# A change to a kernel

A Trainium2 kernel in raw Bass. Each change is traced through the code before it is run; then its result is given, and at the end why.

## The inputs

From the reference program:

~~~python
D_MODEL = 2048
BATCH = 1
SEQ = 256
DEPTH = 1
DEC_BATCH = 8
DEC_SEQ = 4
PAST_LEN = 256
PAGE_SIZE = 128
RW_HEADS = 16
RW_HEAD = 64
RW_WIDTH = RW_HEADS * RW_HEAD
D_DECAY_LORA = 96
D_AAA_LORA = 96
D_GATE_LORA = 128
RW_COLS = 3 * RW_WIDTH + D_DECAY_LORA + D_AAA_LORA + D_GATE_LORA
GN_EPS = 64e-5
ATT_HEADS = 8
KV_HEADS = 2
HEAD_DIM = 128
ATT_WIDTH = ATT_HEADS * HEAD_DIM
KV_WIDTH = KV_HEADS * HEAD_DIM
IDX_HEADS = 16
IDX_DIM = 64
IDX_W_SCALE = (IDX_HEADS * IDX_DIM) ** -0.5
TOPK_MAX = 256
Q_BLOCK = 128
ROPE_THETA = 10000.0
ATT_COLS = ATT_WIDTH + 2 * KV_WIDTH + IDX_HEADS * IDX_DIM + IDX_DIM + IDX_HEADS
GATE_COLS = 2 * D_MODEL
IN_COLS = RW_COLS + ATT_COLS + GATE_COLS
D_FF = 5632
CONV_W = 3
RMS_EPS = 1e-6
kernel_name = "rwkv7_dsa_gated_hybrid_step"
~~~

The reference program's inputs, by name, type and shape:

~~~text
x_prompt: float32 [1, 256, 2048]
x_sample: float32 [8, 4, 2048]
cache_k: float32 [1, 20, 128, 2, 128]
cache_v: float32 [1, 20, 128, 2, 128]
cache_kidx: float32 [1, 20, 128, 64]
state_wkv: float32 [1, 8, 16, 64, 64]
state_shift: float32 [1, 8, 3392]
state_conv: float32 [1, 8, 2, 5632]
page_table: int32 [8, 2]
norm1: float32 [1, 2048]
w_in: float32 [1, 2048, 10128]
rw_mu: float32 [1, 3392]
rw_w0: float32 [1, 1024]
rw_w2: float32 [1, 96, 1024]
rw_a0: float32 [1, 1024]
rw_a2: float32 [1, 96, 1024]
rw_g2: float32 [1, 128, 1024]
rw_k_k: float32 [1, 1024]
rw_k_a: float32 [1, 1024]
rw_r_k: float32 [1, 1024]
rw_lnx_w: float32 [1, 1024]
rw_lnx_b: float32 [1, 1024]
p_rw: float32 [1, 1024, 2048]
p_att: float32 [1, 1024, 2048]
w_o: float32 [1, 2048, 2048]
norm2: float32 [1, 2048]
w_up: float32 [1, 2048, 11264]
conv_w: float32 [1, 3, 5632]
conv_b: float32 [1, 5632]
w_down: float32 [1, 5632, 2048]
norm_f: float32 [2048]
~~~

## The kernel

This version passes the check below. Parts that the changes do not touch are left out, as marked.

~~~python
from contextlib import ExitStack
import numpy as np
import concourse.bass as bass
from concourse import mybir
F32 = mybir.dt.float32
F32R = mybir.dt.float32r
I32 = mybir.dt.int32
ALU = mybir.AluOpType
ACT = mybir.ActivationFunctionType
AX = mybir.AxisListType
P = 128
D_MODEL = 2048
SEQ = 256
DB, DS = 8, 4
NS = DB * DS
# ... lines 16 to 18 left out
HEADS_RW, HD = 16, 64
RW_WIDTH = HEADS_RW * HD
# ... lines 21 to 32 left out
KT = D_MODEL // P
FT = D_FF // P
RW_T = 27
ATT_T = 21
PAIRS = RW_WIDTH // P
E = 1 + SEQ + DB * (1 + DS)
TE = E - 1
T_LW, T_LA, T_LG = 24, 25, 26
# ... lines 41 to 43 left out
CH = 64
BL = 32
# ... lines 46 to 56 left out
U_GATE = U_IN + RW_T + ATT_T
# ... lines 58 to 61 left out
def constants():
# ... lines 63 to 69 left out
    c["head_ones"] = blk(HD)
# ... lines 71 to 77 left out
    c["m_ab"] = np.concatenate([packed(up), packed(upi)], 1)
# ... lines 79 to 89 left out
    both = slice(0, 2 * NS)
# ... lines 91 to 98 left out
    pick = np.zeros((P, 2, 2, NS))
    for x in range(2):
        for r in range(2):
            for g in range(4):
                for t in range(DS):
                    pick[BL * g + 16 * x + DS * g + t, x, r, 16 * r + DS * g + t] = 1.0
    c["pick"] = pick.reshape(P, -1)
# ... lines 106 to 149 left out
for _i, _t in enumerate(ROPE_TILES[:-1]):
# ... lines 151 to 155 left out
ATT_STEPS = [("sample", 0), (0, 0), (0, 1), (1, 0), (1, 1), ("sample", 1)]
PAIR_STEPS = 16
TOKEN_TILES = (0, P, N - P)
UP_STEPS = 6
O_QUARTERS = (8, 12, 0, 4)
# ... lines 161 to 168 stand in the diff
PR_MUR, PR_MUK, PR_MUV, PR_A0H, PR_KK, PR_KA, PR_RK, PR_LW, PR_LB, NPRM = range(10)
class Steps:
    def __init__(self, eng, sem):
        self.eng, self.sem, self.n, self.base = eng, sem, 0, 0
    def mark(self, ins):
# ... lines 174 to 195 left out
def spread(x, axis, shape):
    return x.unsqueeze(axis).broadcast_to(shape)
def build(nc, a, o):
# ... lines 199 to 216 left out
    LMU = m("lora_mu", [P, 3])
# ... lines 218 to 220 left out
    WRAW = m("w_raw", [P, 2, KT, P])
# ... lines 222 to 232 left out
    COLS = m("cols", [P, RW_T + ATT_T, E])
    AC = m("att_consts", [P, ATT_C.shape[1]])
    SHP = m("shift_prev", [P, RW_T, DB])
    SHO = m("shift_out", [P, RW_T, 1 + DB])
# ... lines 237 to 252 left out
    RELU = m("relu", [P, 2, 2 * SEQ + 16])
# ... lines 254 to 258 left out
    m = region(big + (4 * (RW_T + 8) * E + 31) // 32 * 32)
# ... lines 260 to 263 left out
    RKV = m("rkv", [P, 3, N])
# ... lines 265 to 285 left out
    MRB = m("mat_rb", [P, 4, CH])
# ... lines 287 to 306 left out
    ST = m("state", [P, NCH, HD])
    UVM = m("uv_by_request", [P, 2, DB // 2 * HD])
    LORA = m("lora", [P, 3, P])
    SIN = m("state_s", [P, DB, HD])
    MBKS = m("mat_bk_s", [2 * NS, 2, 2 * NS])
    SPR = m("state_prod", [P, 2, P])
# ... lines 313 to 355 left out
    eye_ch, m_ab, eye_bl, m16u, m32u = (cst(x) for x in ("eye_ch", "m_ab", "eye_bl", "m16u", "m32u"))
# ... lines 357 to 359 left out
    pick = cst("pick").rearrange("p (x r n) -> p x r n", x=2, r=2)
    tri_s = cst("small")[:, 3 * NS:3 * NS + 5 * DB]
    ms_req = cst("small", 2 * NS)[:, 3 * NS + 5 * DB:3 * NS + 6 * DB]
    h_spill = nc.dram_tensor("h_spill", [P, KT * N], F32, kind="Internal").ap()
    with ExitStack() as ctx:
        BK = [ctx.enter_context(nc.psum_tensor(f"bank{i}", [P, 512], F32)) for i in range(8)]
        sems = {}
        def sem(name):
            if name not in sems:
                sems[name] = ctx.enter_context(nc.semaphore(name))
            return sems[name]
        block = ctx.enter_context(nc.Block())
        mm, tr = nc.tensor.matmul, nc.tensor.transpose
        actv = nc.scalar.activation
        V = nc.vector
# ... lines 375 to 389 left out
                              rows_of(a["cache_v"][bass.ds(page, 1), g])).then_inc(sem(landed), 16)
        @block.sync
        def _(sp):
            sp.dma_start(NORMS[:], a["norms"]).then_inc(sem("norms_in"), 16)
            def load_x(t0, t1, landed):
# ... lines 395 to 402 stand in the diff
            load_x(12, 16, "x_in3")
            def load(n, slot, src, kt=KT):
                sp.wait_ge(sem("w_split"), n - 1)
                dst = WRAW[:, slot, 0:kt, :].rearrange("p k c -> p (k c)")
                sp.dma_start(dst, src).then_inc(sem(f"w_in{slot}"), 16)
                if isinstance(n, int) and n == 2:
                    sp.dma_start(MC[:], a["main_c"]).then_inc(sem("main_c_in"), 16)
            def section(name, u0, count, per, kt=KT):
                src = a[name].rearrange("(g j) p f -> g j p f", j=per)
                def body(g):
                    for j in range(per):
                        one = src[g, j] if isinstance(g, int) else rows_of(src[bass.ds(g, 1), j])
                        load(g * per + (u0 + j), j % 2, one, kt)
                if u0 == 0:
                    for n in range(2, per):
                        load(n, n % 2, src[0, n], kt)
                    with sp.Fori(1, LATE_CACHE_GROUP) as g:
                        body(g)
                    sp.wait_ge(sem("ptab_in"), 16)
                    page = 0
                    for n in range(LATE_CACHE_GROUP * per, count):
                        load(n, n % 2, src[n // per, n % per], kt)
                        if n == LATE_CACHE_GROUP * per:
                            sp.wait_ge(sem("pv"), 1)
                        for _ in range(2 - n % 2):
                            if page < 8:
                                load_kv(sp, 4 + page // 2, page % 2, "kv_in1")
                                page += 1
                    return
                with sp.Fori(0, count // per) as g:
                    body(g)
            section("w_in", U_IN, RW_T + ATT_T, 4)
# ... lines 435 to 439 left out
            sp.wait_ge(sem("att_out"), 16 * 3)
            sp.wait_ge(sem("shift_moved"), 32)
            sp.wait_ge(sem("sout_done"), 16 * PAIRS)
            sp.wait_ge(sem("stout_done"), 16 * PAIRS)
            sp.wait_ge(sem("out_done"), 16 * (1 + len(Y_PARTS)))
# ... lines 445 to 455 left out
        def split_lo(eng, n, slot, kt=KT):
            eng.wait_ge(sem("w_hi"), n + 1)
            eng.tensor_tensor(WLO[:, slot, 0:kt], WRAW[:, slot, 0:kt], WHI[:, slot, 0:kt].bitcast(F32),
# ... lines 459 to 461 left out
        def split_part(dve, n, slot, part):
            if part == 0:
                dve.wait_ge(sem("w_hi"), n + 1)
            k = slice(4 * part, 4 * part + 4)
            ins = dve.tensor_tensor(WLO[:, slot, k], WRAW[:, slot, k], WHI[:, slot, k].bitcast(F32), ALU.subtract)
            if part == 3:
                ins.then_inc(sem("w_split"), 1)
        def split_hi(act, n, slot, kt=KT):
            act.wait_ge(sem(f"w_in{slot}"), unit_landed(n, slot))
            if n_ge2(n):
                act.wait_ge(sem("unit_done"), n - 1)
            actv(WHI[:, slot, 0:kt], WRAW[:, slot, 0:kt], ACT.Copy).then_inc(sem("w_hi"), 3 if isinstance(n, int) and n == 2 else 1)
# ... lines 474 to 476 left out
        def _(pe):
# ... lines 478 to 482 left out
            def last_sum(k, total, squares):
                pe.wait_ge(sem("norm_sq_used"), KT * k + KT - 1)
                mm(BK[2][:, 0:N], mean_ones, total[:], start=True, stop=False, skip_group_check=True)
                pe.wait_ge(sem("norm_sq"), KT * (k + 1))
                mm(BK[2][:, 0:N], mean_ones, squares[:, (KT - 1) % 2, :], start=False, stop=True,
                   skip_group_check=True).then_inc(sem("norm_sq_used"), 1)
            def blocks(n, slot, ks, out, rhs, first=True, last=True, k_from=0, split_from=None):
                for k in ks:
# ... lines 491 to 493 left out
                    mm(out, wl, hi, start=first and k == ks[0], stop=False, skip_group_check=True)
                    mm(out, w, lo, start=False, stop=False, skip_group_check=True)
                    ins = mm(out, w, hi, start=False, stop=last and k == ks[-1], skip_group_check=True)
                return ins
            def first_units():
                for s in range(4):
                    slot = s % 2
                    for u in range(FIRST):
# ... lines 502 to 506 left out
                        for k in range(4):
# ... lines 508 to 511 left out
                            mm(out, wl, hi, start=t == 0, stop=False, skip_group_check=True)
                            mm(out, w, lo, start=False, stop=False, skip_group_check=True)
                            ins = mm(out, w, hi, start=False, stop=t == KT - 1, skip_group_check=True)
# ... lines 515 to 524 left out
            def index_weights():
                for qt in range(2):
                    ins = tr(BK[4][:, qt * P:(qt + 1) * P], COLS[:, T_LW, 1 + qt * P:1 + (qt + 1) * P], ident)
                mm(BK[5][:, 0:NS], acst("sel_head"), samples(COLS[:, T_LW, 1 + SEQ:E], 5), start=True,
                   stop=True).then_inc(sem("wi_rows"), 1)
            for n in range(FIRST, FIRST_COLS):
# ... lines 531 to 533 left out
                for q in range(4):
                    if n == SWAP + 1:
                        pe.wait_ge(sem("x_split"), KT + q + 1)
                    ins = blocks(n, n % 2, range(4 * q, 4 * q + 4), BK[n % 2][:, 0:N], XN, q == 0, q == 3)
                    if n == SWAP and q < 3:
                        ins.then_inc(sem("x_used"), 1)
                    if q == 3:
                        ins.then_inc(sem("unit_done"), 1)
# ... lines 542 to 548 stand in the diff
                while count and made[0] < FIRST_COLS * KT:
                    j, k = divmod(made[0], KT)
                    todo = min(count, KT - k)
                    n = FIRST_COLS + j
                    if k == 0:
# ... lines 554 to 560 left out
            fill_cols(FILL_ROPE)
            pe.wait_ge(sem("roped"), len(ROPE_TILES))
            pe.wait_ge(sem("ki_in"), 16 * 2 * 2 * DB)
            for c in range(4):
# ... lines 565 to 578 left out
                fill_cols(FILL_REQUESTS)
# ... lines 580 to 582 left out
            fill_cols(FILL_TOPK_S)
            for n, (qt, heads) in enumerate(DOT_STEPS, 4):
                pe.wait_ge(sem("relu"), n - 1)
                keys = (qt + 1) * P
                for x, i in enumerate(heads):
# ... lines 588 to 592 left out
                fill_cols(FILL_DOTS[n - 4])
# ... lines 594 to 599 left out
            fill_cols(FILL_TOPK)
            def sample_scores(half):
# ... lines 602 to 604 left out
                mm(BK[7][:, 0:KEYS_S], acst("sel_query", NS)[:, half * P:(half + 1) * P], BIASS[:], start=True, stop=False,
                   skip_group_check=True)
                for g in range(KVH):
                    for b in range(4):
                        q = QZ[:, g, b].rearrange("p h t -> p (h t)")
                        mm(BK[7][32 * b:32 * b + 32, 0:PAST], q, KC[:, b, g, :], start=False, stop=False, skip_group_check=True)
                    for b in range(4):
                        q = QZ[:, g, b].rearrange("p h t -> p (h t)")
                        c0 = SEQ + DS * (4 * half + b)
                        ins = mm(BK[7][32 * b:32 * b + 32, PAST:KEYS_S], q, COLS[:, T_K + g, c0:c0 + DS], start=False,
                                 stop=g == 1, skip_group_check=True)
# ... lines 616 to 624 left out
            def sample_step(n, half):
# ... lines 626 to 638 left out
                for kc in range(2):
                    for b in range(4):
                        c0 = kc * P + 32 * b
                        mm(BK[6][32 * b:32 * b + 32, 0:KVH * HDIM], PRT[:, c0:c0 + 32], VC[:, b, kc, :], start=kc == 0, stop=False,
                           skip_group_check=True)
                for b in range(4):
                    c0 = 2 * P + 32 * b
                    ins = mm(BK[6][32 * b:32 * b + 32, 0:KVH * HDIM], PRT[0:DS, c0:c0 + 32], VNEW[:, b, :], start=False, stop=True,
                             skip_group_check=True)
# ... lines 648 to 686 left out
            fill_cols(FILL_SAMPLE)
            for n, (kind, which) in enumerate(ATT_STEPS):
# ... lines 689 to 698 left out
            halves = [slice(0, 64), slice(64, 128)]
            def lora_za(v):
# ... lines 701 to 704 left out
                lw = COLS[:, T_LW]
                for tt, t0 in enumerate(TOKEN_TILES):
# ... lines 707 to 709 left out
            def lora_g(v):
                mm(BK[7][:, 0:N], LORA[:, 2, :], COLS[:, T_LG, 0:N], start=True, stop=True).then_inc(sem("g_mm"), 1)
# ... lines 712 to 724 left out
            def pair(it, last=False):
                pos = [0]
                def fill(count):
                    while count:
                        j, k = divmod(pos[0], KT)
                        todo = min(count, KT - k)
                        n = it * 4 + (U_GATE + j)
                        if k == 0:
                            pe.wait_ge(sem("w_split"), n + 1)
                            pe.wait_ge(sem("unit_out"), n - 1)
                        if last and j == 3:
                            for i in range(k, k + todo):
                                ins = blocks(n, j % 2, [O_QUARTERS[i // 4] + i % 4], BK[j % 2][:, 0:N], XN, i == 0, i + 1 == KT)
                                if i % 4 == 3 and i + 1 < KT:
                                    ins.then_inc(sem("x_used"), 1)
                        else:
                            ins = blocks(n, j % 2, range(k, k + todo), BK[j % 2][:, 0:N], XN, k == 0, k + todo == KT)
                        if k + todo == KT:
                            ins.then_inc(sem("unit_done"), 1)
# ... lines 744 to 750 stand in the diff
                        ins = tr(BK[2 + tt][:, w * P:(w + 1) * P], src[:, tt * P:(tt + 1) * P], ident)
                ins.then_inc(sem("tok_mm"), 1)
                chunks = [(tt, par) for tt in range(2) for par in range(2)]
                for tt, par in chunks:
                    for b in range(2):
                        c0, q = (2 * tt + par) * CH + b * BL, slice((2 * par + b) * BL, (2 * par + b + 1) * BL)
                        for e, h in enumerate(halves):
                            mm(BK[5 + e][q, tt * P:tt * P + BL], BT[h, c0:c0 + BL], AR[h, 0, c0:c0 + BL], start=True, stop=True)
                for tt, par in chunks:
                    c0 = (2 * tt + par) * CH
                    for e, h in enumerate(halves):
                        mm(BK[5 + e][halves[par], tt * P + CH:(tt + 1) * P], BT[h, c0:c0 + CH], AR[h, 1, c0:c0 + CH],
                           start=True, stop=True)
                for tt, par in chunks:
                    c0 = (2 * tt + par) * CH
                    for e, h in enumerate(halves):
                        ins = mm(BK[5 + e][halves[par], SEQ + tt * P:SEQ + (tt + 1) * P], KTL[h, c0:c0 + CH],
# ... lines 768 to 771 left out
                for tt, par in chunks:
                    c0 = (2 * tt + par) * CH
                    for e, h in enumerate(halves):
                        mm(BK[(4, 7)[e]][halves[par], tt * BL:(tt + 1) * BL], AR[h, 0, c0:c0 + CH], BT[h, c0:c0 + BL],
                           start=True, stop=True)
                for e, h in enumerate(halves):
                    both = BKS[h].rearrange("p x n -> p (x n)")
                    mm(BK[(4, 7)[e]][0:2 * NS, P:P + 2 * NS], both, ARS[h].rearrange("p r x n -> p x r n"), start=True, stop=True)
                pe.wait_ge(sem("v_twice"), v)
# ... lines 781 to 787 stand in the diff
                    for u in range(4):
                        for q in quads:
                            ins = mm(BK[bank][q, u * w:(u + 1) * w], lhs[q, u], rhs[q, u], start=True, stop=True)
                    ins.then_inc(sem("inv_mm"), 1)
                U, T = UT[:, :, 0, :], UT[:, :, 1, :]
# ... lines 793 to 796 left out
                fill(3)
                pe.wait_ge(sem("inv_l"), v * 8 - 7)
                settle(pe)
                blockwise(3, L2, UT, True)
                fill(3)
                pe.wait_ge(sem("inv_l"), v * 8 - 6)
                settle(pe)
                blockwise(2, L1, UT, True)
                fill(3)
                pe.wait_ge(sem("inv_l"), v * 8 - 5)
# ... lines 807 to 814 left out
                for r in range(2):
                    for g, q in enumerate(quads):
                        for e, h in enumerate(halves):
                            mm(BK[(4, 7)[e]][q, 256 + r * HD:256 + (r + 1) * HD], ARS[h, r].rearrange("p x n -> p (x n)"), SIN[h, 4 * r + g, :],
                               start=True, stop=True)
                for tt in range(2):
                    for e in range(2):
                        for r in halves:
                            mm(BK[4][r, (2 * tt + e) * CH:(2 * tt + e + 1) * CH], MK[r, 2 * e + tt, 0:CH],
                               TOK[r, tt, 2, e * HD:(e + 1) * HD], start=True, stop=True)
                def grown(banks, part, tt, lhs, rhs, e, par, start=False):
                    c0 = part * P + tt * CH
                    return mm(BK[banks[par]][halves[e], c0:c0 + CH], lhs, rhs, start=start, stop=False, skip_group_check=True)
                grow, read = (6, 7), (4, 3)
                for tt in range(2):
                    for e in range(2):
                        for par, r in enumerate(halves):
                            ins = grown(grow, 0, tt, TOK[r, tt, 1, e * HD:(e + 1) * HD], TOK[r, tt, 2, e * HD:(e + 1) * HD], e, par,
                                        tt == 0)
                ins.then_inc(sem("m1_mm"), 1)
                fill(3)
                for merge in range(2):
                    pe.wait_ge(sem("inv_l"), v * 8 - 4 + merge * 2)
# ... lines 838 to 846 left out
                    if merge == 0:
# ... lines 848 to 852 left out
                        for e in range(2):
                            mm(BK[5][0:NS, 256 + e * 64:320 + e * 64], MBKS[NS:2 * NS, e, 0:NS],
                               TOKS[NS:2 * NS, 1, e * HD:(e + 1) * HD], start=e == 0, stop=False, skip_group_check=True)
                        for r in range(2):
                            ins = mm(BK[5][0:NS, 256:384], pick[:, 0, r], SPR[:, r, :], start=False, stop=r == 1,
                                     skip_group_check=True)
                        ins.then_inc(sem("rhs_s_mm"), 1)
                    fill(3)
                    pe.wait_ge(sem("inv_u"), v * 2 - 1 + merge)
                    pe.wait_ge(sem("inv_l"), v * 8 - 3 + merge * 2)
# ... lines 863 to 878 left out
                    fill(3)
                pe.wait_ge(sem("m1"), v)
                pe.wait_ge(sem("inv_l"), v * 8)
                settle(pe)
                for tt in range(2):
                    for e in range(2):
                        for r in halves:
                            ins = mm(BK[2 + tt][r, e * P:(e + 1) * P], TT[r, 2 * e + tt], TOK[r, tt, 1:4:2, e * HD:(e + 1) * HD],
                                     start=True, stop=True)
                ins.then_inc(sem("wu_mm"), 1)
                pe.wait_ge(sem("uv_s"), v)
                settle(pe)
                for e, h in enumerate(halves):
# ... lines 892 to 898 stand in the diff
                settle(pe)
                for tt in range(2):
                    for e in range(2):
                        for par, r in enumerate(halves):
                            grown(grow, 0, tt, TOK[r, tt, 0, e * HD:(e + 1) * HD], WU[r, 0, 2 * e + tt, :], e, par)
                later = [(tt, e, par) for tt, par in ((0, 1), (1, 0), (1, 1)) for e in range(2)]
                for tt, e, par in later:
                    r = halves[par]
                    ins = grown(grow, 1, tt, WU[r, 1, 2 * e + tt, :], TOK[r, tt, 0, e * HD:(e + 1) * HD], e, par)
                ins.then_inc(sem("map_mm"), 1)
                for tt in range(2):
                    for e in range(2):
                        for par, r in enumerate(halves):
                            grown(read, 0, tt, TOK[r, tt, 2, e * HD:(e + 1) * HD], MK[r, 2 * e + tt, CH:2 * CH], e, par, tt == 0)
                for tt in range(2):
                    for e in range(2):
                        for par, r in enumerate(halves):
                            grown(read, 0, tt, WU[r, 0, 2 * e + tt, :], MRB[r, 2 * e + tt, :], e, par)
                for tt, e, par in later:
                    r = halves[par]
                    ins = grown(read, 1, tt, WU[r, 1, 2 * e + tt, :], MRB[r, 2 * e + tt, :], e, par)
                ins.then_inc(sem("read_mm"), 1)
                for r, rows in enumerate(halves):
                    for e, h in enumerate(halves):
                        ins = mm(BK[(5, 2)[r]][h, 0:256], TOKS[rows, 0, e * HD:(e + 1) * HD], UVM[rows, e, :], start=True, stop=True)
                ins.then_inc(sem("state_s_mm"), 1)
                for c in range(1, NCH):
                    tt, par = divmod(c, 2)
                    fill(2)
# ... lines 928 to 930 left out
                    for e, h in enumerate(halves):
# ... lines 932 to 936 left out
                    for e, h in enumerate(halves):
                        ins = grown(read, 0, tt, ST[h, c - 1, :], QT[h, c, :], e, par)
                ins.then_inc(sem("y_mm"), 1)
                fill(2)
# ... lines 941 to 950 left out
                fill(4)
# ... lines 952 to 955 left out
                fill(6)
                if not last:
                    bonus_mm(it + 2)
                fill(KT * 4 - pos[0])
# ... lines 960 to 974 left out
            def p_units(g):
                for j in range(4):
# ... lines 977 to 983 left out
                    for i, k in enumerate(O_QUARTERS):
# ... lines 985 to 1037 left out
                           k_from=q * DK).then_inc(sem("unit_done"), 1)
            down_units(0)
            with pe.Fori(1, KT // 2) as g:
                down_units(g)
            last_sum(2, FSUM, FSQ)
        @block.scalar
# ... lines 1044 to 1049 stand in the diff
                act.wait_ge(sem(landed), 16)
                for t in range(t0, t1):
                    actv(XN[:, 0, t, :], XRAW[:, t, :], ACT.Copy, scale=NORMS[:, 0, t:t + 1]).then_inc(sem("x_hi"), 1)
            def first_squares(i):
                q = slice(4 * i, 4 * i + 4)
                actv(SQ[:, q, :], XRAW[:, q, :], ACT.Square).then_inc(sem("norm_sq"), 3)
            def first_weights(s, parts):
                for part in parts:
                    k = slice(4 * part, 4 * part + 4)
                    actv(WHI[:, s, k], WRAW[:, s, k], ACT.Copy).then_inc(sem("w_part_hi"), 1)
            act.wait_ge(sem("norms_in"), 16)
            actv(ROOT[:, 0:1], NORMS[:, 0, 0:1], ACT.Copy)
            act.wait_ge(sem("w_first_in"), 16)
# ... lines 1063 to 1081 stand in the diff
            actv(ROOT[:, 0:1], MEANS[:, 0:1], ACT.Sqrt)
            def norm_root(k, rstd):
                if k == 1:
                    actv(ROOT[:, 0:1], ident[:, 0:1], ACT.Sqrt)
                act.wait_ge(sem("norm_ms"), k + 1)
# ... lines 1087 to 1095 left out
            def rotate(i):
# ... lines 1097 to 1101 left out
                for p in range(0, P, half):
                    q = p ^ half
                    ins = actv(RB[p:p + half, i % 2, :], COLS[q:q + half, t, 1:E], ACT.Copy)
                ins.then_inc(sem("rot"), 1)
            def unit_out(tile, j):
                actv(tile[:, 1:1 + SEQ], BK[j % 2][:, 0:SEQ], ACT.Copy)
                actv(samples(tile[:, 1 + SEQ:E], 5), by_request(BK[j % 2][:, SEQ:N]), ACT.Copy).then_inc(sem("unit_out"), 1)
            def first_unit(n):
# ... lines 1110 to 1118 left out
                split_hi(act, n + 2, n % 2)
# ... lines 1120 to 1127 left out
            def filled(count):
                made[0] = min(made[0] + count, FIRST_COLS * KT)
                while made[1] < made[0] // KT:
# ... lines 1131 to 1133 left out
                    split_hi(act, n + 2, n % 2)
# ... lines 1135 to 1141 left out
            for g in range(KVH):
                actv(RT[:, g, 0:SEQ], COLS[:, T_V + g, 1:1 + SEQ], ACT.Copy)
                ins = actv(by_request(RT[:, g, SEQ:N]), samples(COLS[:, T_V + g, 1 + SEQ:E], 5), ACT.Copy)
            ins.then_inc(sem("v_compact"), 1)
            filled(FILL_ROPE + FILL_REQUESTS * 4 + FILL_TOPK_S)
            for n in range(4, 4 + len(DOT_STEPS)):
# ... lines 1148 to 1155 left out
                filled(FILL_DOTS[n - 4])
# ... lines 1157 to 1163 left out
            filled(FILL_TOPK)
            sample_values(0, 0)
            filled(FILL_SAMPLE)
# ... lines 1167 to 1169 left out
            for n, (kind, which) in enumerate(ATT_STEPS):
# ... lines 1171 to 1203 left out
                        ins = actv(q, own, ACT.Copy)
                    ins.then_inc(sem("o_sb"), 1)
                else:
                    actv(COLS[:, T_Q + 4 * which:T_Q + 4 * which + 4, kind * P:(kind + 1) * P],
                         BK[6][:].rearrange("p (r q) -> p r q", r=4), ACT.Copy).then_inc(sem("o_sb"), 1)
# ... lines 1209 to 1215 stand in the diff
            def lora_out(v):
                act.wait_ge(sem("z_mm"), v)
                actv(LDT[:].rearrange("p t f -> p (t f)"), BK[2][:, 0:3 * P], ACT.Tanh, scale=0.5).then_inc(sem("z_tanh"), 1)
                act.wait_ge(sem("a_mm"), v)
                act.wait_ge(sem("prm"), v)
                actv(AG[:], BK[6][:, 0:N], ACT.Tanh, bias=PRM[:, PR_A0H:PR_A0H + 1], scale=0.5).then_inc(sem("a_tanh"), 1)
            def decay_and_mix(it, v):
# ... lines 1223 to 1227 left out
                actv(VV[:], spread(RKV[:, 2, SEQ:N], 1, [P, 2, NS]), ACT.Copy).then_inc(sem("v_twice"), 1)
            def kk_square(it, v):
                act.wait_ge(sem("rkv"), v)
                actv(SQK[:], RKV[:, 1, :], ACT.Square, scale=PRM[:, PR_KK:PR_KK + 1]).then_inc(sem("kk_sq"), 1)
# ... lines 1232 to 1247 left out
            def mix_cur(it, v):
                act.wait_ge(sem("bonus"), v)
                cur = rwv[:, :, bass.ds(it + 1, 1), :].rearrange("p j o e -> p (j o) e")
                for j in (1, 0, 2):
                    rest = step(REST[:, bass.ds(it + 1, 1), j:j + 1])
                    actv(RKV[:, j, 0:SEQ], cur[:, j, 1:1 + SEQ], ACT.Copy, scale=rest)
                    ins = actv(by_request(RKV[:, j, SEQ:N]), samples(cur[:, j, 1 + SEQ:E], 5), ACT.Copy, scale=rest)
                ins.then_inc(sem("mix_cur"), 1)
            def pair(it, last=False):
                v = it + 1
                def stream(j):
# ... lines 1259 to 1264 left out
                    split_hi(act, n + 2, j % 2)
# ... lines 1266 to 1282 left out
                for e in range(2):
                    src = BK[(4, 7)[e]][:, 256:384].rearrange("p (r f) -> p r f", r=2)
                    ins = actv(SPR[:, :, e * HD:(e + 1) * HD], src, ACT.Copy)
# ... lines 1286 to 1309 left out
                actv(YQ[:], BK[5][:, 0:N], ACT.Sqrt, bias=gn_eps, scale=1.0 / HD).then_inc(sem("y_std"), 1)
# ... lines 1311 to 1313 left out
                if last:
                    for i, k in enumerate(O_QUARTERS):
# ... lines 1316 to 1343 left out
            def p_units(g):
                for j in range(4):
# ... lines 1346 to 1351 left out
                    split_hi(act, n + 2, j % 2)
# ... lines 1353 to 1357 left out
            def o_units(g):
                for j in range(4):
# ... lines 1360 to 1369 left out
                    split_hi(act, g * 4 + (U_O + j + 2), j % 2)
# ... lines 1371 to 1380 left out
            def up_units(g):
                for j in range(2):
                    n = g * 4 + (U_UP + 2 * j)
                    act.wait_ge(sem("unit_done"), n + 1)
                    split_hi(act, n + 2, 0)
                    act.wait_ge(sem("conv_done"), g * 2 + (j + 1))
                    actv(CV[:, j, 1, :], CV[:, j, 0, :], ACT.Silu).then_inc(sem("silu"), 1)
                    split_hi(act, n + 3, 1)
# ... lines 1389 to 1401 left out
            def down_units(g, count=2 * DU):
                for j in range(2 * DU):
                    tile, q = divmod(j, DU)
                    if j < count:
                        split_hi(act, g * (2 * DU) + (U_DOWN + j + 2), j % 2, DK)
# ... lines 1407 to 1410 left out
                    if q == DU - 1:
# ... lines 1412 to 1414 left out
                        if tile == 0 and count == 2 * DU:
                            if isinstance(g, int):
                                nxt, src = H2[:, 2:4, :].rearrange("p k n -> p (k n)"), h_spill[:, 2 * N:4 * N]
                            else:
                                nxt = h2v[:, bass.ds(g + 1, 1), :, :].rearrange("p o j n -> p (o j n)")
                                src = h_spillv[:, bass.ds(g + 1, 1), :].rearrange("p o f -> p (o f)")
                            act.dma_start(nxt, src).then_inc(sem("h_back"), 16)
# ... lines 1422 to 1433 left out
            for i, k in enumerate(Y_PARTS):
# ... lines 1435 to 1480 left out
        def _(dve):
# ... lines 1482 to 1495 left out
            def first_lo(t0, t1):
                for t in range(t0, t1):
                    dve.wait_ge(sem("x_hi"), t + 1)
                    V.scalar_tensor_tensor(XN[:, 1, t, :], XRAW[:, t, :], NORMS[:, 0, t:t + 1], XN[:, 0, t, :].bitcast(F32),
                                           ALU.mult, ALU.subtract).then_inc(sem("x_split"), 1)
            def first_weights(s, parts):
                for part in parts:
                    dve.wait_ge(sem("w_part_hi"), 4 * s + part + 1)
                    k = slice(4 * part, 4 * part + 4)
                    V.tensor_tensor(WLO[:, s, k], WRAW[:, s, k], WHI[:, s, k].bitcast(F32),
                                    ALU.subtract).then_inc(sem("w_part" if part < 3 else "w_split"), 1)
# ... lines 1507 to 1509 left out
            def scaled_out(n):
# ... lines 1511 to 1513 left out
                V.tensor_tensor(samples(tile[:, 1 + SEQ:E], 5), by_request(bank[:, SEQ:N]), by_request(RSTD[:, SEQ:N]),
# ... lines 1515 to 1525 left out
            first_weights(0, [0])
            dve.wait_ge(sem("norms_in"), 16)
            first_lo(0, 4)
            first_weights(0, [1, 2, 3])
            first_lo(4, 8)
# ... lines 1531 to 1538 stand in the diff
            st.done(V.tensor_tensor(SQ[:, 0:2, :], SQ[:, 0:2, :], SQ[:, 2:4, :], ALU.add))
            V.tensor_tensor(SQ[:, 0, :], SQ[:, 0, :], SQ[:, 1, :], ALU.add).then_inc(sem("norm_sq"), 4)
            split_lo(dve, 4, 0)
            norm_rstd(0, RSTD)
            V.memset(COLS[:, FIRST_COLS:, 0:1], 0.0)
            V.memset(COLS[:, RW_T:, 1 + SEQ:E:5], 0.0)
# ... lines 1545 to 1550 left out
            def rope(i):
# ... lines 1552 to 1555 left out
                st.done(V.tensor_tensor(RT[:, 1, :], COLS[:, t, 1:E], acst("cos_" + kind), ALU.mult))
# ... lines 1557 to 1576 left out
            for n in range(FIRST - 1, FIRST_COLS):
# ... lines 1578 to 1584 left out
                    normed(i)
                if n == SWAP - 1:
                    for i in range(3):
                        norm_lo(i)
                if n == SWAP:
# ... lines 1590 to 1596 stand in the diff
                    index_weights()
                for i in ROPES_BY_UNIT.get(n + 1, []):
                    rope(i)
                    if i == AH - 1:
                        group_queries(0)
# ... lines 1602 to 1625 left out
            streamed(FILL_ROPE + 4 * FILL_REQUESTS)
            dve.wait_ge(sem("mixed"), 4)
            st.done(V.tensor_tensor(ACS[:], BK[6][0:NS, 0:KEYS_S], acst("causal_s", NS), ALU.add))
            st.done(select(ACS[:], TOPK_S, BIASS[:], acst("causal_s", NS), FILL_TOPK_S))
# ... lines 1630 to 1633 left out
            for n, (qt, heads) in enumerate(DOT_STEPS, 4):
# ... lines 1635 to 1637 left out
                terms = [(x, i, par) for x, i in enumerate(heads) for par in range(2)]
                for x, i, par in terms:
                    src = RELU[:, n % 2, par * SEQ + x * keys:par * SEQ + (x + 1) * keys]
                    w = WI[:, qt, 2 * i + par:2 * i + par + 1]
                    ins = V.scalar_tensor_tensor(acc, src, w, acc if i or par else causal[qt], ALU.mult, ALU.add)
# ... lines 1643 to 1646 left out
                streamed(FILL_DOTS[n - 4])
# ... lines 1648 to 1650 left out
            select(ACC[:, 1, :], TOPK_P, BIASP[:, 1, :], causal[1], FILL_TOPK).then_inc(sem("bias_ready"), 1)
            dve.wait_ge(sem("bias_ready"), 1)
            for n, (kind, which) in enumerate(ATT_STEPS):
# ... lines 1654 to 1656 left out
                if kind == "sample":
# ... lines 1658 to 1661 left out
                    streamed(FILL_P_T if n else FILL_SAMPLE)
# ... lines 1663 to 1670 left out
                for x in range(kind + 1):
                    ins = V.scalar_tensor_tensor(probs[:, x * per:(x + 1) * per], BK[2 + x][:].rearrange("p (r k) -> p r k", r=per),
                                                 HDIM ** -0.5, spread(BIASP[:, kind, 0:keys], 1, [P, per, keys]), ALU.mult, ALU.add)
# ... lines 1674 to 1683 left out
                if kind:
                    dve.wait_ge(sem("p_t"), n + 1)
                    dve.wait_ge(sem("pv"), n)
                    V.tensor_copy(PRT[:, 512:1024], BK[5][:]).then_inc(sem("p_sb2"), 1)
            def last_tokens(t0, t1):
# ... lines 1689 to 1695 stand in the diff
            dve.wait_ge(sem("o_sb"), 6)
            dve.wait_ge(sem("pv"), 6)
            dve.wait_ge(sem("params_in"), 32)
            def mix(src, dst, mu):
                st.done(mix_diff(src))
                return mix_add(src, dst, mu)
            def mix_diff(src):
                return V.tensor_tensor(DIFF[:], src[:, :, 0:TE], src[:, :, 1:E], ALU.subtract)
            def mix_add(src, dst, mu):
                for j in range(3):
                    V.scalar_tensor_tensor(dst[:, j, 0:SEQ], DIFF[:, j, 0:SEQ], mu[:, j:j + 1], src[:, j, 1:1 + SEQ],
                                           ALU.mult, ALU.add)
# ... lines 1708 to 1714 stand in the diff
            st.done(V.tensor_scalar(PRM_ALL[:, :, PR_KA], PRM_ALL[:, :, PR_KA], 0.5, None, ALU.mult))
            streamed(FILL_MIX)
            dve.wait_ge(sem("lora_act"), 1)
            st.mark(V.memset(COLS[LORA_W:LORA_W + 1, T_LW, 0:N], 1.0))
            st.mark(V.tensor_scalar(COLS[:, T_LG, 0:N], COLS[:, T_LG, 0:N], 0.5, 0.5, ALU.mult, ALU.add))
# ... lines 1720 to 1729 left out
            def mix_prev(it, j):
                prev = columns(it)
                mu = PRM[:, j:j + 1]
                V.scalar_tensor_tensor(RKV[:, j, 0:SEQ], prev[:, j, 0:SEQ], mu, RKV[:, j, 0:SEQ], ALU.mult, ALU.add)
                return V.scalar_tensor_tensor(by_request(RKV[:, j, SEQ:N]), samples(prev[:, j, SEQ:TE], 5), mu,
                                              by_request(RKV[:, j, SEQ:N]), ALU.mult, ALU.add)
            halves = [slice(0, 64), slice(64, 128)]
            def k_mixed(v):
                dve.wait_ge(sem("rkv"), v)
                dve.wait_ge(sem("k_part"), v)
                st.done(V.scalar_tensor_tensor(KP[:], KP[:], 1.0, RKV[:, 1, :], ALU.add, ALU.mult))
                V.scalar_tensor_tensor(RKR[:], RKV[:, 0, :], PRM[:, PR_RK:PR_RK + 1], KP[:], ALU.mult,
                                       ALU.mult).then_inc(sem("rkr"), 1)
            def head(it, v):
                r_, k_, v_ = RKV[:, 0, :], RKV[:, 1, :], RKV[:, 2, :]
# ... lines 1745 to 1773 left out
            def pair(it, last=False):
# ... lines 1775 to 1785 left out
                for e in range(2):
                    src = BK[5 + e][:, 0:2 * P].rearrange("p (u f) -> p u f", u=2)[:, :, 0:BL]
                    ins = V.tensor_tensor(U[:, 2 * e:2 * e + 2], src, spread(m16u, 1, [P, 2, BL]), ALU.mult)
                st.done(ins)
                V.transpose(L1[:], U).then_inc(sem("block16"), 1)
                st.mark(V.tensor_tensor(T, U, spread(eye_bl, 1, [P, 4, BL]), ALU.add))
                for e in range(2):
# ... lines 1793 to 1807 stand in the diff
                V.transpose(LB[:], UB[:])
# ... lines 1809 to 1815 stand in the diff
                V.tensor_copy(U, u)
                add_t(t, 2)
                dve.wait_ge(sem("toks_sb"), v)
                for e in range(2):
                    ins = V.tensor_tensor(MBKS[:, e, :], BK[(4, 7)[e]][0:2 * NS, P:P + 2 * NS], ms_ab, ALU.mult)
                st.done(ins)
                V.transpose(MLS[:], MBKS[0:NS, :, 0:NS])
                V.tensor_tensor(TS[:], MBKS[0:NS, :, 0:NS], spread(ident[0:NS, 0:NS], 1, [NS, 2, NS]), ALU.add).then_inc(sem("mats"), 1)
                dve.wait_ge(sem("mats"), v)
                inv(3)
# ... lines 1826 to 1836 stand in the diff
                V.tensor_tensor(TS[:], TS[:], BK[3][0:NS, 256:256 + 2 * NS].rearrange("p (e f) -> p e f", e=2),
                                ALU.add).then_inc(sem("ts"), 1)
                V.tensor_copy(RS[:], BK[5][0:NS, 256:384]).then_inc(sem("rhs_s"), 1)
                inv(6)
                add_t(blocks(3), 6)
                V.transpose(L1[:], T).then_inc(sem("inv_l"), 1)
                st.mark(V.tensor_tensor(TT[:].rearrange("p u (k f) -> p u k f", k=2), spread(T, 2, [P, 4, 2, BL]),
                                        spread(own_block, 1, [P, 4, 2, BL]), ALU.mult))
                dve.wait_ge(sem("u_s_mm"), v)
                st.done(V.tensor_copy(TOKS[0:NS, 1, :], BK[5][0:NS, P:2 * P]))
                for r, rows in enumerate(halves):
                    uv = TOKS[0:2 * NS, 1, :].rearrange("p (e f) -> p e f", e=2)
                    own = ms_req[:, 4 * r:4 * r + 4].unsqueeze(1).unsqueeze(3).broadcast_to([2 * NS, 2, DB // 2, HD])
                    ins = V.tensor_tensor(UVM[rows].rearrange("p e (b f) -> p e b f", f=HD),
                                          spread(uv, 2, [2 * NS, 2, DB // 2, HD]), own, ALU.mult)
                ins.then_inc(sem("uv_s"), 1)
                split_part(dve, n + 2, 0, 0)
# ... lines 1854 to 1857 left out
                ins.then_inc(sem("inv_l"), 1)
# ... lines 1859 to 1861 left out
                split_part(dve, n + 2, 0, 1)
                dve.wait_ge(sem("wu_mm"), v)
                V.tensor_copy(w_and_u(1), BK[3][:, 0:256].rearrange("p (e x f) -> p e x f", e=2, x=2)).then_inc(sem("u_tok"), 1)
                split_part(dve, n + 2, 0, 2)
                split_part(dve, n + 2, 0, 3)
# ... lines 1867 to 1872 left out
                V.tensor_tensor(MT[:, 1::2, :], grid(7, P, 2), spread(eye_ch, 1, [P, 2, CH]), ALU.add)
# ... lines 1874 to 1888 left out
                for r in range(2):
                    half = SIN[:, 4 * r:4 * r + 4, :]
                    ins = V.tensor_tensor(half, half, BK[(5, 2)[r]][:, 0:256].rearrange("p (b f) -> p b f", f=HD), ALU.add)
# ... lines 1892 to 1899 left out
                V.tensor_tensor(SIN[:], SIN[:], spread(PC[:, NCH:], 2, [P, DB, HD]), ALU.mult).then_inc(sem("state_s_done"), 1)
                dve.wait_ge(sem("y"), v)
                dve.wait_ge(sem("y_mean"), v)
                V.scalar_tensor_tensor(YS[:], BK[5][:, 0:N], -1.0 / HD, YS[:], ALU.mult, ALU.add).then_inc(sem("y_centred"), 1)
                if not last:
                    kk_max(it + 2)
                for part in range(2):
                    split_part(dve, n + 3, 1, part)
                if not last:
                    k_mixed(it + 2)
                for part in range(2, 4):
                    split_part(dve, n + 3, 1, part)
# ... lines 1912 to 1926 left out
            st.mark(mix(columns(0), RKV, PRM))
# ... lines 1928 to 1942 left out
            for i, k in enumerate(O_QUARTERS):
# ... lines 1944 to 2066 left out
            for k in Y_PARTS:
                V.tensor_tensor(YO[:, k, :], YO[:, k, :], spread(FRSTD[:], 1, [P, k.stop - k.start, N]),
# ... lines 2069 to 2080 left out
OUTS = {"y": (P, KT, N), "k": (P, KVH, N), "v": (P, KVH, N), "ki": (ID, N), "wkv_p": (PAIRS, P, HD),
        "wkv_s": (PAIRS, P, DB, HD), "shift": (P, RW_T, 1 + DB), "conv": (P, FT, 2 + 2 * DB)}
def kernel(**inputs):
# ... lines 2084 to 2088 left out
    w_in = w1["w_in"]
    rw, att, gate = w_in[:, :RW_COLS], w_in[:, RW_COLS:-2 * D_MODEL], w_in[:, -2 * D_MODEL:]
# ... lines 2091 to 2095 left out
    lw = rw[:, T_LW * P:(T_LW + 1) * P]
    rw = np.concatenate([rw[:, :T_LW * P], lw[:, :WI_ROW], wi, lw[:, WI_ROW + IH:], rw[:, (T_LW + 1) * P:]], 1)
# ... lines 2098 to 2100 left out
    arr["w_in"] = np.roll(units(np.concatenate([rw, att[:, :att_n], qi, ki, ki], 1)), -FIRST_COLS, 0)
    first = arr["w_in"][:FIRST].reshape(FIRST, P, 4, KT // 4 * P)
    arr["w_in"][:FIRST] = first.transpose(2, 1, 0, 3).reshape(FIRST, P, D_MODEL)
# ... lines 2104 to 2114 left out
    arr["lora_mu"] = mu[:, T_LW:]
    lora = np.zeros((PAIRS, P, 3, P), np.float32)
    for i, (k, rows) in enumerate((("rw_w2", LORA_W), ("rw_a2", LORA_A), ("rw_g2", LORA_G))):
# ... lines 2118 to 2120 left out
    arr["shift_prev"] = rw_tiles(w1["state_shift"]).reshape(DB, RW_T, P).transpose(2, 1, 0)
    arr["state_s"] = w1["state_wkv"].reshape(DB, PAIRS, 2, HD, HD).transpose(1, 2, 4, 0, 3).reshape(PAIRS, P, DB, HD)
# ... lines 2123 to 2145 left out
    wp = r["wkv_p"].reshape(HEADS_RW, HD, HD).transpose(0, 2, 1)
    ws = r["wkv_s"].reshape(PAIRS, 2, HD, DB, HD).transpose(3, 0, 1, 4, 2).reshape(DB, HEADS_RW, HD, HD)
# ... lines 2148 to 2154 left out
~~~

## The check

Each version is built for the chip and then run in the instruction-level simulator with its race detector on. The run must end, and the outputs must be finite and agree with the reference within bounds. A version can fail by a data race, a semaphore race, a deadlock, NaN or inf, wrong values, a read of memory that it has not written, or a refusal by the build. The simulator fills memory that was never written with NaN and refuses most reads of bytes that still belong to an earlier tile.

## Change 1, to the kernel above

~~~diff
--- before.py
+++ after.py
@@ -161,8 +161,8 @@
 Y_PARTS = (slice(0, 4), slice(4, 8), slice(8, 12), slice(12, 14), slice(14, 16))
 LATE_CACHE_GROUP = 9
 FILL_MIX, FILL_LORA, FILL_FIRST, FILL_DECAY, FILL_BONUS = 14, 14, 10, 4, 8
-FILL_ROPE, FILL_REQUESTS, FILL_TOPK_S, FILL_TOPK, FILL_SAMPLE = 12, 2, 22, 36, 14
-FILL_DOTS = (3,) * 4 + (4,) * 8
+FILL_ROPE, FILL_REQUESTS, FILL_TOPK_S, FILL_TOPK, FILL_SAMPLE = 12, 2, 25, 30, 14
+FILL_DOTS = (4, 4, 4, 3) + (4,) * 8
 FILL_SCORES, FILL_SOFTMAX, FILL_P_T, FILL_PV = 8, 14, 5, 4
 SPLIT_LAG = 5
 EARLY_LAG = 2
@@ -395,8 +395,8 @@
                 sp.dma_start(XRAW[:, t0:t1, :], a["x"][:, t0:t1, :]).then_inc(sem(landed), 16)
             load_x(0, 2, "x_in0")
             load_x(2, 4, "x_in0b")
-            sp.dma_start(WRAW[:, 0, 4:KT, :].rearrange("p k c -> p (k c)"),
-                         a["w_in"][0][:, 4 * P:]).then_inc(sem("w_in0"), 16)
+            sp.dma_start(WRAW[:, 0, 8:KT, :].rearrange("p k c -> p (k c)"),
+                         a["w_in"][0][:, 8 * P:]).then_inc(sem("w_in0"), 16)
             load_x(4, 8, "x_in1")
             sp.dma_start(WRAW[:, 1, :, :].rearrange("p k c -> p (k c)"), a["w_in"][1]).then_inc(sem("w_in1"), 16)
             load_x(8, 12, "x_in2")
@@ -542,7 +542,7 @@
                     if n == FIRST_ROPE - 1 and q == 1:
                         pe.wait_ge(sem("main_c_in"), 16)
                         pe.wait_ge(sem("att_c_lora_in"), 16)
-                        pe.wait_ge(sem("slots"), 1)
+                        pe.wait_ge(sem("cols_set"), 1)
                         index_weights()
             made = [0]
             def fill_cols(count):
@@ -744,7 +744,6 @@
                         pos[0] += todo
                         count -= todo
                 v = it + 1
-                fill(2)
                 pe.wait_ge(sem("ar_ready"), v)
                 for w, src in enumerate((BT, KTL, RKV[:, 2, :], AR[:, 0, :])):
                     for tt in range(2):
@@ -781,7 +780,7 @@
                 settle(pe)
                 tr(BK[4][0:2 * NS, 288:416], BKS[:].rearrange("p x n -> p (x n)"), ident)
                 tr(BK[7][0:2 * NS, 288:416], VV[:].rearrange("p x n -> p (x n)"), ident).then_inc(sem("k_mm"), 1)
-                fill(3)
+                fill(5)
                 quads = [slice(g * BL, (g + 1) * BL) for g in range(4)]
                 def blockwise(bank, lhs, rhs, both=False):
                     w = 2 * BL if both else BL
@@ -892,7 +891,9 @@
                     mm(BK[5][h, 384:416], TOKS[0:2 * NS, 1, e * HD:(e + 1) * HD], MBKS[:, e, NS:2 * NS], start=True, stop=False,
                        skip_group_check=True)
                 for r in range(2):
-                    mm(BK[5][:, 384:416], SPR[:, r, :], pick[:, 1, r], start=False, stop=r == 1, skip_group_check=True)
+                    for e, h in enumerate(halves):
+                        mm(BK[5][h, 384:416], SPR[:, r, e * HD:(e + 1) * HD], pick[:, 1, r], start=False, stop=r == 1,
+                           skip_group_check=True)
                 fill(2)
                 pe.wait_ge(sem("w_tok"), v)
                 pe.wait_ge(sem("u_tok"), v)
@@ -1044,6 +1045,8 @@
         def _(act):
             act.dma_start(WRAW[:, 0, 0:4, :].rearrange("p k c -> p (k c)"),
                           a["w_in"][0][:, 0:4 * P]).then_inc(sem("w_first_in"), 16)
+            act.dma_start(WRAW[:, 0, 4:8, :].rearrange("p k c -> p (k c)"),
+                          a["w_in"][0][:, 4 * P:8 * P]).then_inc(sem("w_second_in"), 16)
             for dst, src in ((PRM_ALL, "pair_params"), (LMU, "lora_mu")):
                 act.dma_start(dst[:], a[src]).then_inc(sem("params_in"), 16)
             def first_hi(t0, t1, landed):
@@ -1063,19 +1066,21 @@
             first_weights(0, [0])
             first_hi(0, 2, "x_in0")
             first_hi(2, 4, "x_in0b")
+            act.wait_ge(sem("w_second_in"), 16)
+            first_weights(0, [1])
             act.wait_ge(sem("w_in0"), 16)
-            first_weights(0, [1, 2, 3])
+            first_weights(0, [2, 3])
             first_hi(4, 8, "x_in1")
-            first_squares(0)
             act.wait_ge(sem("w_in1"), 16)
             first_weights(1, [0, 1, 2, 3])
             first_hi(8, 12, "x_in2")
-            first_squares(1)
             split_hi(act, 2, 0)
             first_hi(12, 16, "x_in3")
+            first_squares(0)
+            first_squares(1)
+            split_hi(act, 3, 1)
             first_squares(2)
             first_squares(3)
-            split_hi(act, 3, 1)
             split_hi(act, 4, 0)
             act.dma_start(SHP[:], a["shift_prev"]).then_inc(sem("shift_moved"), 16)
             act.dma_start(AC[:], a["att_c"]).then_inc(sem("att_c_lora_in"), 16)
@@ -1209,7 +1214,7 @@
             act.wait_ge(sem("pv"), len(ATT_STEPS))
             act.dma_start(LORA[:], a["lora"][0]).then_inc(sem("att_c_lora_in"), 16)
             filled(FILL_MIX)
-            act.wait_ge(sem("lora_mix"), 1)
+            act.wait_ge(sem("cols_set"), 2)
             actv(COLS[0:LORA_W, T_LW, 0:N], RKV[0:LORA_W, 0, :], ACT.Tanh)
             actv(COLS[0:LORA_A, T_LA, 0:N], RKV[0:LORA_A, 1, :], ACT.Copy)
             actv(COLS[:, T_LG, 0:N], RKV[:, 2, :], ACT.Tanh, scale=0.5).then_inc(sem("lora_act"), 1)
@@ -1531,8 +1536,8 @@
             first_weights(1, [0, 1, 2, 3])
             first_lo(8, 12)
             split_lo(dve, 2, 0)
+            first_lo(12, 16)
             add_quarter(1)
-            first_lo(12, 16)
             split_lo(dve, 3, 1)
             add_quarter(2)
             add_quarter(3)
@@ -1590,7 +1595,7 @@
                     dve.wait_ge(sem("x_split"), KT + 4)
                     V.memset(COLS[:, 0:FIRST_COLS, 0:1], 0.0)
                     dve.wait_ge(sem("shift_moved"), 16)
-                    V.tensor_copy(COLS[:, 0:RW_T, 1 + SEQ:E:5], SHP[:]).then_inc(sem("slots"), 1)
+                    V.tensor_copy(COLS[:, 0:RW_T, 1 + SEQ:E:5], SHP[:]).then_inc(sem("cols_set"), 1)
                     V.memset(QZ[:].rearrange("p g b h t -> p (g b h t)"), 0.0)
                 if n + 1 == FIRST_ROPE - 1:
                     dve.wait_ge(sem("att_c_lora_in"), 16)
@@ -1689,7 +1694,7 @@
                 V.tensor_copy(SHO[:, t0:t1, 0:1], COLS[:, t0:t1, SEQ:SEQ + 1])
                 return V.tensor_copy(SHO[:, t0:t1, 1:1 + DB], COLS[:, t0:t1, SEQ + 5:E:5])
             dve.wait_ge(sem("unit_out"), FIRST_COLS + 17)
-            dve.wait_ge(sem("slots"), 1)
+            dve.wait_ge(sem("cols_set"), 1)
             last_tokens(24, RW_T)
             last_tokens(0, 17)
             streamed(FILL_P_T + FILL_PV, EARLY_LAG)
@@ -1708,7 +1713,7 @@
                     ins = V.scalar_tensor_tensor(by_request(dst[:, j, SEQ:N]), samples(DIFF[:, j, SEQ:TE], 5), mu[:, j:j + 1],
                                                  samples(src[:, j, 1 + SEQ:E], 5), ALU.mult, ALU.add)
                 return ins
-            mix(COLS[:, T_LW:T_LG + 1, :], RKV, LMU).then_inc(sem("lora_mix"), 1)
+            mix(COLS[:, T_LW:T_LG + 1, :], RKV, LMU).then_inc(sem("cols_set"), 1)
             V.tensor_scalar(NKA[:, :, 0], PRM_ALL[:, :, PR_KA], -0.5, None, ALU.mult)
             V.tensor_scalar(REST[:], PRM_ALL[:, :, PR_MUR:PR_MUV + 1], -1.0, 1.0, ALU.mult, ALU.add)
             V.tensor_scalar(PRM_ALL[:, :, PR_A0H], PRM_ALL[:, :, PR_A0H], 0.5, None, ALU.mult)
@@ -1793,15 +1798,11 @@
                     src = BK[5 + e][:, 0:2 * P].rearrange("p (u f) -> p u f", u=2)[:, :, 0:BL]
                     ins = V.tensor_tensor(UB[:, 2 * e:2 * e + 2, :], src, spread(m32u, 1, [P, 2, BL]), ALU.mult)
                 st.done(ins)
-                for e in range(2):
-                    src = BK[5 + e][:].rearrange("p (u f) -> p u f", u=4)
-                    V.tensor_tensor(MRB[:, 2 * e:2 * e + 2, :], src[:, 0:2, CH:P], spread(m_ab[:, CH:P], 1, [P, 2, CH]), ALU.mult)
                 def inv(k):
                     dve.wait_ge(sem("inv_mm"), v * 8 - 8 + k)
                 def add_t(src, k):
                     V.tensor_tensor(T, T, src, ALU.add).then_inc(sem("inv_l"), 1)
                     dve.wait_ge(sem("inv_l"), v * 8 - 8 + k)
-                split_part(dve, n + 1, 1, 0)
                 inv(1)
                 V.transpose(L2[:], blocks(2))
                 V.tensor_copy(U, blocks(2)).then_inc(sem("inv_l"), 1)
@@ -1809,7 +1810,7 @@
                 for e in range(2):
                     src = BK[5 + e][:].rearrange("p (u f) -> p u f", u=4)
                     V.tensor_tensor(MK[:, 2 * e:2 * e + 2, :], src[:, 2:4, :], spread(m_ab, 1, [P, 2, P]), ALU.mult)
-                split_part(dve, n + 1, 1, 1)
+                split_part(dve, n + 1, 1, 0)
                 inv(2)
                 u, t = parts(3)
                 V.transpose(L1[:], u)
@@ -1826,11 +1827,15 @@
                 u, t = parts(2)
                 V.transpose(L2[:], u)
                 add_t(t, 3)
+                for e in range(2):
+                    src = BK[5 + e][:].rearrange("p (u f) -> p u f", u=4)
+                    V.tensor_tensor(MRB[:, 2 * e:2 * e + 2, :], src[:, 0:2, CH:P], spread(m_ab[:, CH:P], 1, [P, 2, CH]), ALU.mult)
+                split_part(dve, n + 1, 1, 1)
                 split_part(dve, n + 1, 1, 2)
-                split_part(dve, n + 1, 1, 3)
                 inv(4)
                 add_t(blocks(3), 4)
                 V.transpose(L1[:], T).then_inc(sem("inv_l"), 1)
+                split_part(dve, n + 1, 1, 3)
                 dve.wait_ge(sem("l2s_mm"), v)
                 V.tensor_copy(L2S[:], BK[5][0:NS, 0:2 * NS].rearrange("p (e f) -> p e f", e=2)).then_inc(sem("l2s"), 1)
                 dve.wait_ge(sem("rhs_s_mm"), v)
~~~

### Trace

1. The diff, in order.
 - Fill constants: `FILL_TOPK_S` 22→25, `FILL_TOPK` 36→30, first dots (3,3,3,3)→(4,4,4,3).
 - SP: the `w_in0` DMA covers k 8:16 of WRAW slot 0. ACT gains a k 4:8 DMA on `w_second_in`.
 - PE, ACT, DVE: `slots` and `lora_mix` become one semaphore, `cols_set`.
 - PE pair: `fill(2)` before `ar_ready` goes, and the later `fill(3)` becomes `fill(5)`.
 - PE: the `pick[:, 1, r]` matmul is split per half e, into BK5 columns 384:416.
 - ACT: `first_squares(0)`, `first_squares(1)` and `split_hi(act, 3, 1)` move. DVE: `first_lo(12, 16)` goes ahead of `add_quarter(1)`.
 - DVE pair: the MRB evacuation of BK5/BK6 moves from before `inv(1)` to after `add_t(t, 3)`. Split parts 0, 1 and 3 of unit n+1 move later.

2. Fill constants. Cumulative positions: 12 after rope, 20 after four requests, then 45. The dots end at 49, 53, 57, 60, 64, 68, 72, 76, 80, 84, 88, 92; top-k ends at 122, sample at 136. The old list gave 42, 45, 48, 51, 54, 58 ... 86, 122, 136, so the totals meet again at 122. Could PE start a unit whose split DVE has not reached? Unit j=3 starts at 48 in the first dot step and needs the split that follows unit 1's end at 32. Taking `SPLIT_LAG` 5 as a delay gives 37, inside the 45 of top-k S. Unit j=4 starts at 64 in dot index 5; unit 2 ended at 48, plus 5 is 53, reached in index 1. Unit j=5 starts at 80 in index 9, and 64+5=69 falls in index 6. Unit j=6 needs 85, in index 10. All three engines use the same constants, so no cycle shows.

3. First weights. WRAW slot 0 is now filled as 0:4, 4:8 and 8:16, with no gap or overlap. ACT waits `w_first_in` before part 0, `w_second_in` before part 1 and `w_in0` before parts 2 and 3. DVE's `first_weights` waits `w_part_hi` 4*s+part+1, incremented in the unchanged order 0,1,2,3, so its WRAW reads follow the landing. The next load of slot 0 (n=2) waits `w_split` ≥ 1, after DVE's part 3. `w_in0` still receives one increment of 16 from this transfer. Each DMA has its own count, as the Trainium skill's DMA page wants for transfers in flight.

4. Square order. Does `add_quarter(1)` now wait on something behind a DVE item? ACT runs hi(12,16), squares 0 and 1, `split_hi` 3, squares 2 and 3, `split_hi` 4. DVE runs split 2, lo(12,16), quarter 1, split 3, quarters 2 and 3, split 4. `split_hi(act, 3, 1)` needs `unit_done` ≥ 2. The host packing puts one x quarter of four units in each early slot, so that needs x tiles 0..7 and slots 0 and 1, all earlier on DVE. `w_hi` goes 3, 4, 5 and the DVE waits are 3, 4, 5. `norm_sq` is 4*3+4 = 16 = KT, unchanged. The body of `add_quarter` is left out, but its supplying order 0,1,2,3 stands.

5. `cols_set`. Both increments are DVE's. The first is on the SHP copy; DVE waits `cols_set` ≥ 1 before `last_tokens`, and `mix` comes later. So value 1 can only mean the first and 2 only both. PE waits 1 and ACT waits 2, in place of the two old waits. No ambiguous increment.

6. The pick matmul. `SPR[:, r, e*HD:(e+1)*HD]` is K=128, M=64; the output is the 64 partitions h by 32 columns. That is the row half the old M=128 product wrote. The start=True matmuls run over both halves before the r loop, so each quadrant's bits are already set by its own group. The sum is the same.

7. Removed `fill(2)`. The first fill carried waits `w_split` ≥ n+1 and `unit_out` ≥ n-1. Unit n is now first touched after `k_mm`, with the same waits. The tok transposes write BK2/BK3 behind `ar_ready`; DVE's previous pair waited `y` and read both banks before it. The full head is left out, so nothing more can be said. Counts stay 2+3=5, and the closing `fill(KT * 4 - pos[0])` balances.

8. Split parts in the pair. PE positions: 5, then 8, 11, 14, then the fill after `m1_mm` reaches 17 and starts unit n+1, needing `w_split` n+2 from part 3. Part 3 now follows DVE's `inv(4)`. The fourth `inv_mm` depends on inv_l v*8-5, whose PE wait is printed just before lines 807 to 814. With the fourth product issued there, DVE gets through part 3 before PE blocks, so there is no cycle on the printed lines.

9. MRB's reads. The DVE order is now `add_t(t, 3)`, which increments inv_l to v*8-5; then, for e in 0,1, reading `src[:, 0:2, CH:P]` of BK5 and BK6, columns 64:128 and 192:256, all 128 partitions; then split parts 1 and 2; then `inv(4)` and `add_t(blocks(3), 4)`, raising inv_l to v*8-4. The first DVE increment after the MRB reads is therefore v*8-4.
 Which PE write next touches BK6? `grow = (6, 7)`, and `grown(grow, 0, tt, ...)` writes `BK[banks[par]][halves[e], c0:c0 + CH]` with c0 = 0*128 + tt*64. For par=0 that is BK6, columns 0:64 at tt=0 and 64:128 at tt=1, both halves. So columns 64:128 of BK6 are exactly bytes MRB reads for e=1.

10. What orders the two? Printed PE waits before that write: inv_l v*8-7, v*8-6, v*8-5. The last is met by `add_t(t, 3)`, ahead of the MRB instructions in DVE order. The wait for v*8-4 stands in the merge loop, after `m1_mm` and its `fill(3)`. In the old code MRB preceded `inv(1)` and the inv_l increment v*8-7, so every PE wait covered it. MK's read, before `inv(2)`, is still covered by v*8-6.

11. Could another wait close it? `w_split` n+2 comes from part 3, after MRB, but the printed positions reach 16 only in the fill after `m1_mm`. `mats` is signalled before `inv(3)`, hence before MRB. Lines 807 to 814 are left out; a wait there could be for inv_l v*8-4 or `w_split` n+2, and the first is what PE waits for separately at merge 0. None is printed.

12. Same-bank effect. Even disjoint columns would not help: the Trainium skill's PSUM page says a TensorE write and a VectorE read of one bank and quadrant at the same time raise a collision and return wrong data. Here the bytes overlap as well. If DVE is late, MRB takes `grown` products instead of the `BT`-`AR` products.

13. MRB's consumer. `grown(read, 0, ...)` reads MRB after `u_tok`, a DVE increment well after the new position, so the write side closes. Only the PSUM read is exposed.

14. Weighing. Steps 2 to 8 show no fault. Step 9 leaves DVE's read of BK6 columns 64:128 unordered with PE's grow matmuls in every pair, from the first one. Forecast: the race detector reports a PE write against a DVE read in BK6, unless one of the left-out lines 807 to 814 orders them.

Verdict before the run: it fails with a data race (chance of passing: 27 in 100).

### Result

The version failed with a data race.

~~~text
PsumBankConflict: PSUM bank conflict (core 0): PE WRITE(bank5) and the earlier DVE READ(bank5) both use PSUM bank 5, partitions 0-31, and nothing orders them: the earlier instruction is DVE instruction #412 and engine PE is only synchronized with DVE instructions through #411.
Prior Instruction I-9029 : DVE TensorTensor wait:S[inv_l]>=R[DVE_tmp_9023] out=[dt.float32@mat_rb_106_set:[[256, 128], [1, 128]]] in=[dt.float32@bank5_set+64:[[512, 128], [128, 2], [1, 64]], dt.float32@main_consts_49_set+515:[[1011, 128], [0, 2], [1, 64]]] op=AluOpType.mult 
Current Instruction I-3569 :  PE Matmult out=[dt.float32@bank5_set:[[512, 32], [1, 32]]] in=[dt.float32@m_low_s_130_set:[[64, 32], [1, 32]], dt.float32@mat_bk_s_123_set:[[128, 32], [1, 32]]] start_tensor_calc=True stop_tensor_calc=True tile_size=(32, 32) tile_position=(0, 0) 
~~~

## Trying a fix

Steps 9 and 10 found the late MRB reads. DVE #412 is the e=0 read, `bank5_set+64`; #411 is likely `add_t(t, 3)`. The write is the left-out MLS/MBKS product in bank 5, not bank 6. Both reads must precede that increment; before `inv(3)` suffices.

~~~diff
--- before.py
+++ after.py
@@ -1824,11 +1824,11 @@
                 V.tensor_tensor(TS[:], MBKS[0:NS, :, 0:NS], spread(ident[0:NS, 0:NS], 1, [NS, 2, NS]), ALU.add).then_inc(sem("mats"), 1)
                 dve.wait_ge(sem("mats"), v)
+                for e in range(2):
+                    src = BK[5 + e][:].rearrange("p (u f) -> p u f", u=4)
+                    V.tensor_tensor(MRB[:, 2 * e:2 * e + 2, :], src[:, 0:2, CH:P], spread(m_ab[:, CH:P], 1, [P, 2, CH]), ALU.mult)
                 inv(3)
                 u, t = parts(2)
                 V.transpose(L2[:], u)
                 add_t(t, 3)
-                for e in range(2):
-                    src = BK[5 + e][:].rearrange("p (u f) -> p u f", u=4)
-                    V.tensor_tensor(MRB[:, 2 * e:2 * e + 2, :], src[:, 0:2, CH:P], spread(m_ab[:, CH:P], 1, [P, 2, CH]), ALU.mult)
                 split_part(dve, n + 1, 1, 1)
                 split_part(dve, n + 1, 1, 2)
~~~

Both MRB reads now precede `add_t(t, 3)`, whose increment to v*8-5 PE awaits before the reported bank 5 write and the grow products in bank 6. Between the waits for v*8-6 and v*8-5 the printed PE lines write neither bank. No wait or count changes, so no new cycle arises. What remains is a fault hidden behind this one, such as the moved split parts against left-out fills; that risk looks small. Chance of passing: 88 in 100.

The patched version passed the check.

The pass confirms that both MRB reads now come in time for PE's waits. The patch cures the fault and keeps the rest of the change; the patched version was not run on a chip. It gives up MRB's place behind `add_t(t, 3)`, which now queues behind those reads. The cause's "must precede that increment" is too strong: a separate DVE increment that PE awaits would also order them. No run tested the other hunks alone.

## Why change 1 failed

The deciding rule is the skill's PSUM rule, restated by the message: two engines on one bank and quadrant need an ordering, even where their bytes are disjoint. DVE's `L2S` copy reads `BK[5][0:NS, 0:2 * NS]` after `l2s_mm`, beside MRB's columns. In the original kernel MRB stood ahead even of the increment to v*8-7, so PE's waits covered it. The change put it behind the increment to v*8-5, the last that PE had waited for when it made the reported write.

The skill page reports wrong read data and status 1004 when such accesses overlap, so the results on a chip can be wrong if the two meet.

The trace in hindsight. The forecast of a data race was right. Steps 9 and 10 decided it.

Step 14 is false in "PE write against a DVE read in BK6": the reported pair is in bank 5, on an earlier matmul. Step 9 asked only which write "next touches BK6" and passed over BK5, though the `l2s_mm` copy is printed.

Step 12's remark on disjoint columns is the case that fired. The BK6 pair stays likely; the report stops before it, and the patched version orders it too.

Step 7's ordering of the tok transposes, step 8 and the `unit_done` claim of step 4 rest on left-out lines. The patched version keeps those edits, so the check found no fault there.

To carry over. When a PSUM evacuation is moved later on its engine, check each later access, read or write, by another engine to a bank and quadrant that it reads, disjoint columns included: some wait before that access must be met only by an increment that follows the read in its new place.
